# A change to a kernel

A Trainium2 kernel in Tile. Each change is traced through the code before it is run; then its result is given, and at the end why.

## The reference

~~~python
import jax, jax.numpy as jnp
from jax import lax
import numpy as np
D_MODEL = 1024
BATCH = 1
SEQ = 2048
DEPTH = 2
CHUNK = 64
PLE_DIM = 256
N_A = DEPTH // 2
N_B = DEPTH - N_A
POOL_WINDOWS = (2, 4, 8, 16)
N_POOL_GROUPS = len(POOL_WINDOWS)
POOL_GROUP_DIM = D_MODEL // N_POOL_GROUPS
POOL_WMAX = max(POOL_WINDOWS)
SB_HEADS = 16
SB_HEAD_DIM = D_MODEL // SB_HEADS
SB_SCALE = SB_HEAD_DIM ** -0.5
Q_BLOCK = 128
EPS = 1e-6
kernel_name = "yoco_pool_stickbreaking_hybrid"
def rms_norm(x, g):
    xf = x.astype(jnp.float32)
    y = xf * lax.rsqrt(jnp.mean(xf * xf, axis=-1, keepdims=True) + EPS)
    return (y * g.astype(jnp.float32)).astype(x.dtype)
def pool_mixer(h, w_in, w_group, scale, w_out):
    B, S, _ = h.shape
    u, z = jnp.split(h @ w_in, 2, axis=-1)
    u = u.reshape(B, S, N_POOL_GROUPS, POOL_GROUP_DIM)
    uf = u.astype(jnp.float32)
    cs = jnp.cumsum(uf, axis=1)
    cs_ext = jnp.pad(cs, ((0, 0), (POOL_WMAX, 0), (0, 0), (0, 0)))
    pos1 = jnp.arange(1, S + 1)
    means = []
    for g, w in enumerate(POOL_WINDOWS):
        lo = cs_ext[:, POOL_WMAX - w: POOL_WMAX - w + S, g]
        cnt = jnp.minimum(pos1, w).astype(jnp.float32)[None, :, None]
        means.append((cs[:, :, g] - lo) / cnt)
    pooled = (jnp.stack(means, axis=2) - uf).astype(h.dtype)
    mixed = jnp.einsum('bsgc,gcd->bsgd', pooled, w_group).reshape(B, S, D_MODEL) * scale
    return (mixed * jax.nn.silu(z)) @ w_out
def split_heads(t):
    B, S, _ = t.shape
    return t.reshape(B, S, SB_HEADS, SB_HEAD_DIM).transpose(0, 2, 1, 3)
def stick_breaking_attention(q, k, v):
    S = q.shape[2]
    outs = []
    for blk in range(S // Q_BLOCK):
        t0 = blk * Q_BLOCK
        L = t0 + Q_BLOCK
        logits = jnp.einsum('bhtd,bhsd->bhts', q[:, :, t0:L], k[:, :, :L]).astype(jnp.float32) * SB_SCALE
        t_idx = t0 + jnp.arange(Q_BLOCK)[:, None]
        s_idx = jnp.arange(L)[None, :]
        mask = s_idx < t_idx
        log_keep = jnp.where(mask, jax.nn.log_sigmoid(-logits), 0.0)
        later = lax.cumsum(log_keep, axis=log_keep.ndim - 1, reverse=True) - log_keep
        log_a = jax.nn.log_sigmoid(logits) + later
        a = jnp.where(mask, jnp.exp(log_a), 0.0)
        outs.append(jnp.einsum('bhts,bhsd->bhtd', a.astype(v.dtype), v[:, :, :L]))
    return jnp.concatenate(outs, axis=2)
def setup_inputs(seed: int = 0) -> dict:
    key = jax.random.key(seed)
    ks = jax.random.split(key, 20)
    D, C = D_MODEL, POOL_GROUP_DIM
    f32 = jnp.float32
    def nrm(k, shape, fan_in, gain=1.0):
        return jax.random.normal(k, shape, f32) * (gain * fan_in ** -0.5)
    def gain(k, shape):
        return 1.0 + 0.05 * jax.random.normal(k, shape, f32)
    return {
        "x": jax.random.normal(ks[0], (BATCH, SEQ, D), f32),
        "p": jax.random.normal(ks[1], (DEPTH, BATCH, SEQ, PLE_DIM), f32),
        "a_norm": gain(ks[2], (N_A, D)),
        "a_w_in": nrm(ks[3], (N_A, D, 2 * D), D),
        "a_w_group": nrm(ks[4], (N_A, N_POOL_GROUPS, C, C), C),
        "a_scale": gain(ks[5], (N_A, D)),
        "a_w_out": nrm(ks[6], (N_A, D, D), D, 0.5),
        "kv_norm": gain(ks[7], (D,)),
        "w_kv": nrm(ks[8], (D, 2 * D), D),
        "k_norm": gain(ks[9], (SB_HEAD_DIM,)),
        "b_norm": gain(ks[10], (N_B, D)),
        "b_w_in": nrm(ks[11], (N_B, D, 2 * D), D),
        "b_q_norm": gain(ks[12], (N_B, SB_HEAD_DIM)),
        "b_w_out": nrm(ks[13], (N_B, D, D), D, 0.5),
        "ple_w": nrm(ks[14], (DEPTH, PLE_DIM, D), PLE_DIM, 0.5),
        "ple_gate_w": nrm(ks[15], (DEPTH, D, D), D),
    }
def reference(x, p, a_norm, a_w_in, a_w_group, a_scale, a_w_out, kv_norm, w_kv, k_norm,
              b_norm, b_w_in, b_q_norm, b_w_out, ple_w, ple_gate_w):
    B, S, _ = x.shape
    k_sh = v_sh = None
    for i in range(DEPTH):
        if i < N_A:
            h = rms_norm(x, a_norm[i])
            x = x + pool_mixer(h, a_w_in[i], a_w_group[i], a_scale[i], a_w_out[i])
        else:
            j = i - N_A
            if j == 0:
                kv_in = rms_norm(x, kv_norm)
                k_all, v_all = jnp.split(kv_in @ w_kv, 2, axis=-1)
                k_sh = rms_norm(split_heads(k_all), k_norm)
                v_sh = split_heads(v_all)
            h = rms_norm(x, b_norm[j])
            q, z = jnp.split(h @ b_w_in[j], 2, axis=-1)
            q = rms_norm(split_heads(q), b_q_norm[j])
            o = stick_breaking_attention(q, k_sh, v_sh)
            o = o.transpose(0, 2, 1, 3).reshape(B, S, D_MODEL)
            x = x + (o * jax.nn.silu(z)) @ b_w_out[j]
        x = x + (p[i] @ ple_w[i]) * jax.nn.sigmoid(x @ ple_gate_w[i])
    return x
_drawn_inputs = setup_inputs
def setup_inputs(seed=0):
    import zlib
    import numpy as np
    out = dict(_drawn_inputs(seed))
    spreads = {}
    factors = {'a_norm': 3.169,
     'a_scale': 4.426,
     'kv_norm': 6.002,
     'k_norm': 8.0,
     'b_norm': 5.954,
     'b_q_norm': 8.0}
    for name, (base, spread) in spreads.items():
        noise = np.random.default_rng([zlib.crc32(name.encode()), seed]).standard_normal(out[name].shape)
        drawn = base * np.exp(spread * noise) if base else spread * noise
        out[name] = __import__('jax').numpy.asarray(drawn.astype(out[name].dtype))
    for name, factor in factors.items():
        out[name] = (out[name] * factor).astype(out[name].dtype)
    return out
~~~

## The kernel

This version passes the check below.

~~~python
import heapq
from collections import deque
from contextlib import ExitStack
import concourse.bass as bass
import concourse.tile as tile
from concourse import mybir
from concourse._compat import with_exitstack
from concourse.masks import make_identity
F32 = mybir.dt.float32
F32R = mybir.dt.float32r
AF = mybir.ActivationFunctionType
ALU = mybir.AluOpType
AX = mybir.AxisListType
P = 128
D = 1024
S = 2048
KT = D // P
NH = 16
HD = 64
W5 = 512
WB = 256
NSUB = S // W5
EPS = 1e-6
WIN = (2, 4, 8, 16)
HALO = 16
UNITS = 9
LAG_T, LAG_G = 3, 4
def f(ap):
    return ap.bitcast(F32)
@with_exitstack
def trunk_kernel(ctx, tc, x, p, a_norm, wu_t, wz_a, w_group, a_scale, a_w_out, kv_norm, w_kv,
                 k_norm, b_norm, b_w_q, b_w_z, b_q_norm, b_w_out, ple_a, ple_b, gate_a, gate_b, out):
    nc = tc.nc
    V, A, G = nc.vector, nc.scalar, nc.gpsimd
    state = {"solo": True, "boot": True, "hold": False, "turn": 0, "lo": 0}
    class T:
        @staticmethod
        def matmul(*a, **k):
            return held_in_order(nc.tensor.matmul(*a, **k))
        @staticmethod
        def transpose(*a, **k):
            return held_in_order(nc.tensor.transpose(*a, **k))
    def held_in_order(ins):
        return tc.keep_in_program_order(ins) if state["hold"] else ins
    waiting = []
    time = {"now": 0, "seq": 0}
    def after(n, do):
        heapq.heappush(waiting, (time["now"] + n, time["seq"], do))
        time["seq"] += 1
    def store(n, **k):
        after(n, lambda: nc.sync.dma_start(**k))
    def pass_time(n=1):
        time["now"] += n
        while waiting and waiting[0][0] <= time["now"]:
            heapq.heappop(waiting)[2]()
    def timed(gen):
        for _ in gen:
            pass_time()
            yield
    cp = ctx.enter_context(tc.tile_pool(name="cp", bufs=1))
    dram = ctx.enter_context(tc.tile_pool(name="dram", bufs=1, space=bass.MemoryType.DRAM))
    ident = cp.tile([P, P], F32, name="ident")
    make_identity(nc, ident)
    ones = cp.tile([P, 1], F32, name="ones")
    V.memset(ones, 1.0)
    floor = cp.tile([P, W5], F32, name="floor")
    V.memset(floor, 0.0)
    G.affine_select(out=floor[:, W5 - P :], in_=floor[:, W5 - P :], pattern=[[-1, P]], compare_op=ALU.is_gt,
                    fill=1.0, base=0, channel_multiplier=1)
    neghalf = cp.tile([P, 8], F32, name="neghalf")
    V.memset(neghalf, -0.5)
    rcnt = cp.tile([P, 4, HALO], F32, name="rcnt")
    for g, w in enumerate(WIN):
        V.memset(rcnt[:, g, :], 1.0 / w)
        for i in range(w - 1):
            V.memset(rcnt[:, g, i : i + 1], 1.0 / (i + 1))
    g_a = cp.tile([P, KT], F32, name="g_a")
    gains = cp.tile([P, 3 * KT], F32, name="gains")
    g_s, g_b, g_kv = (gains[:, i * KT : (i + 1) * KT] for i in range(3))
    gqk = cp.tile([P, 1], F32, name="gqk")
    gs = cp.tile([P, 2], F32, name="gs")
    halo = [[cp.tile([P, HALO], F32, name=f"halo{o}_{i}") for i in range(2)] for o in range(KT)]
    for o in range(KT):
        V.memset(halo[o][0], 0.0)
    def scratch(name, shape):
        return dram.tile(shape, F32, name=name)
    x2d = [[scratch(f"x2d{s}_{o}", [P, W5]) for o in range(KT)] for s in range(NSUB)]
    zd = [[scratch(f"zd{s}_{o}", [P, W5]) for o in range(KT)] for s in range(NSUB)]
    od = [[scratch(f"od{s}_{o}", [P, 2, W5]) for o in range(KT)] for s in range(NSUB)]
    qd = [[scratch(f"qd{s}_{h}", [2, HD, W5]) for h in range(NH)] for s in range(NSUB)]
    kd = [[scratch(f"kd{s}_{h}", [2, HD, W5]) for h in range(NH)] for s in range(NSUB)]
    vd = [[scratch(f"vd{s}_{b}", [8, P, 4, P]) for b in range(2)] for s in range(NSUB)]
    ve = [[scratch(f"ve{s}_{b}", [4, W5]) for b in range(2)] for s in range(NSUB)]
    pool = ctx.enter_context(tc.tile_pool(name="pool", bufs=2))
    psum = ctx.enter_context(tc.tile_pool(name="psum", bufs=2, space=bass.MemoryType.PSUM))
    def flat(tag, bufs, dt=F32):
        return lambda nm, dt=dt: pool.tile([P, W5], dt, tag=tag, name=nm, bufs=bufs)
    io = flat("io", 4)
    tmp_ = lambda nm: pool.tile([P, HALO + W5], F32, tag="tmp", name=nm, bufs=6)
    tmp = lambda nm: tmp_(nm)[:, 0:W5]
    row = flat("row", 6)
    keyt = flat("kk", 2, F32R)
    valt = flat("vv", 3, F32R)
    qryt = flat("q", 4, F32R)
    ppt = flat("pp", 9)
    pair = lambda nm: pool.tile([P, 2, W5], F32R, tag="act", name=nm, bufs=16)
    t4 = lambda nm: pool.tile([P, 2, W5], F32R, tag="t4", name=nm, bufs=3)
    att = lambda nm: pool.tile([P, 2, W5], F32R, tag="at", name=nm, bufs=3)
    def bank(tag, nm):
        return psum.tile([P, W5], F32, tag=tag, name=nm)
    def dense():
        if not state["solo"]:
            return bank("psd", "psd")
        state["turn"] += 1
        return bank(("psd", "psl", "pso")[state["turn"] % 3], "psd")
    def turned():
        return bank("psa", "pst").rearrange("q (j t) -> q j t", j=4)
    def rsqrt_mean(out_ap, ss, n, tag):
        w = ss.shape[-1]
        ms = pool.tile([P, w], F32, tag=tag + "ms", name="ms")
        G.tensor_scalar(out=ms, in0=ss, scalar1=1.0 / n, scalar2=EPS, op0=ALU.mult, op1=ALU.add)
        G.tensor_tensor(out=out_ap, in0=ms, in1=neghalf[:, 0:w], op=ALU.pow)
    def booted(ins):
        if state["boot"]:
            tc.keep_in_program_order(ins)
    def split(pr, src, lo):
        A.copy(out=pr[:, 0], in_=src)
        lo.tensor_tensor(out=pr[:, 1], in0=src, in1=f(pr[:, 0]), op=ALU.subtract)
    once = {}
    plan = []
    later = []
    wq = {"out": 0, "back": 0, "cap": 1}
    held = deque()
    def put_split(pr, raw, kts, gain):
        if gain is None:
            A.copy(out=pr[:, 0], in_=raw)
            state["lo"] += 1
            (G if state["lo"] % 3 and not state["boot"] else V).tensor_tensor(out=pr[:, 1], in0=raw, in1=f(pr[:, 0]), op=ALU.subtract)
            return
        for i, kt in enumerate(kts):
            g = gain[:, kt : kt + 1]
            booted(A.activation(out=pr[:, 0, i], in_=raw[:, i], func=AF.Identity, scale=g))
            booted(V.scalar_tensor_tensor(out=pr[:, 1, i], in0=raw[:, i], scalar=g, in1=f(pr[:, 0, i]),
                                          op0=ALU.mult, op1=ALU.subtract))
    def unit(key, src, kts, n, gain, keep):
        kk = len(kts)
        pr = pool.tile([P, 2, kk, n], F32R, tag="wpair", name="wpair", bufs=UNITS)
        if key in once:
            nc.sync.dma_start(out=f(pr), in_=once[key])
            return pr, kts
        raw = io("wraw").rearrange("q (k n) -> q k n", k=kk)
        booted(nc.sync.dma_start(out=raw, in_=src[:, kts[0] : kts[-1] + 1]))
        def finish():
            put_split(pr, raw, kts, gain)
            if keep:
                store(70, out=once[key], in_=f(pr))
        if keep:
            once[key] = scratch(f"once{len(once)}", [P, 2, kk, n])
        if state["boot"]:
            later.append(finish)
        else:
            finish()
        return pr, kts
    def pump():
        while wq["out"] < len(plan) and wq["out"] - wq["back"] < wq["cap"]:
            key, src, kts, n, gain, keep = plan[wq["out"]]
            if src is None and (key not in once or wq["out"] < first_chunk):
                return
            held.append(unit(key, src, kts, n, gain, keep))
            wq["out"] += 1
    def take(n):
        pump()
        return [held.popleft() for _ in range(n)]
    def give_back():
        wq["back"] += 1
        pump()
    PAIRS = [(0, 1), (2, 3), (4, 5), (6, 7)]
    def plan_block(nm, src, b, gain=None, keep=False, order=PAIRS):
        for kts in order:
            plan.append(((nm, b, kts), None if src is None else src[b], kts, WB, gain, keep))
    def plan_wide(nm, src, b, gain, keep):
        for kt in range(KT):
            plan.append(((nm, b, kt), src[b], (kt,), W5, gain, keep))
    def plan_kvq(s, b):
        keep = s >= b
        plan_wide("q", b_w_q, b, g_b, keep)
        plan_wide("k", w_kv, b, g_kv, keep)
        plan_wide("v", w_kv, 2 + b, g_kv, keep)
    def plan_group(g):
        plan.append((("wg", g), w_group[g], (0, 1), WB, None, False))
    def plan_post():
        for b in range(4):
            plan_block("bo", b_w_out, b)
        for b in range(4):
            plan_block("bg", gate_b, b)
            plan_block("bl", ple_b, b, order=PAIRS[:1])
    for s in range(NSUB):
        for g in (3, 2, 1, 0):
            if s == 0:
                plan_group(g)
            plan_block("za", wz_a, g, g_a, True)
            plan_block("wf", None, g)
        for b in range(4):
            plan_block("ao", a_w_out, b, keep=True, order=PAIRS[::-1])
        for b in range(4):
            plan_block("ag", gate_a, b, keep=True)
            plan_block("al", ple_a, b, keep=True, order=PAIRS[:1])
        if s:
            plan_kvq(s, 0)
        for b in range(4):
            plan_block("zb", b_w_z, b, g_b, True)
        if not s:
            plan_kvq(s, 0)
        plan_kvq(s, 1)
        if s == 0:
            first_chunk = len(plan)
    for c in range(NSUB):
        plan_post()
    def product(ps, us, acts, c0, back):
        n = len(acts)
        i = 0
        for u, kts in us:
            for e, kt in enumerate(kts):
                hi, lo = (u[:, l, e, c0 : c0 + P] for l in range(2))
                T.matmul(ps, hi, acts[kt][:, 0], start=(i == 0), stop=False)
                yield
                T.matmul(ps, hi, acts[kt][:, 1], start=False, stop=False)
                yield
                i += 1
                T.matmul(ps, lo, acts[kt][:, 0], start=False, stop=(i == n))
                if back and e == len(kts) - 1:
                    give_back()
                yield
    def product2(pss, us, acts):
        n = sum(len(kts) for _, kts in us)
        i = [0, 0]
        for part, back in ((us[:-1], False), (us[-1:], True)):
            for k in range(2):
                for u, kts in part:
                    for e, kt in enumerate(kts):
                        hi, lo = (u[:, l, e, k * P : k * P + P] for l in range(2))
                        T.matmul(pss[k], hi, acts[kt][:, 0], start=(i[k] == 0), stop=False)
                        yield
                        T.matmul(pss[k], hi, acts[kt][:, 1], start=False, stop=False)
                        yield
                        i[k] += 1
                        T.matmul(pss[k], lo, acts[kt][:, 0], start=False, stop=(i[k] == n))
                        yield
        for _ in us:
            give_back()
    maps = {}
    def fold_load(g):
        raws = {}
        for h in range(2):
            for c in range(2):
                raws[c, h] = io("uraw")
                nc.sync.dma_start(out=raws[c, h], in_=wu_t[2 * g + c, :, h * W5 : (h + 1) * W5])
        fold_split(g, raws)
    def fold_split(g, raws):
        parts = maps[g] = {}
        for h in range(2):
            for c in range(2):
                hi, lo = ppt("uh", F32R), ppt("ul", F32R)
                booted(A.copy(out=hi, in_=raws[c, h]))
                booted(V.tensor_tensor(out=lo, in0=raws[c, h], in1=f(hi), op=ALU.subtract))
                parts[c, h] = (hi, lo)
    def fold(g):
        parts = maps.pop(g)
        (wg, _), = take(1)
        for kts in PAIRS:
            ps = dense().rearrange("q (e n) -> q e n", e=2)
            for e, kt in enumerate(kts):
                ks = slice(kt % 4 * P, kt % 4 * P + P)
                for c in range(2):
                    for l, r in ((0, 0), (1, 0), (0, 1)):
                        T.matmul(ps[:, e], parts[c, kt // 4][l][:, ks], wg[:, r, c],
                                 start=(c == 0 and l == r), stop=(c == 1 and r == 1))
                        yield
            pr = pool.tile([P, 2, 2, WB], F32R, tag="wpair", name="wpair", bufs=UNITS)
            for e, kt in enumerate(kts):
                gn = g_a[:, kt : kt + 1]
                booted(A.activation(out=pr[:, 0, e], in_=ps[:, e], func=AF.Identity, scale=gn))
                booted(V.scalar_tensor_tensor(out=pr[:, 1, e], in0=ps[:, e], scalar=gn, in1=f(pr[:, 0, e]),
                                              op0=ALU.mult, op1=ALU.subtract))
            assert plan[wq["out"]][0] == ("wf", g, kts) and wq["out"] - wq["back"] < UNITS
            held.append((pr, kts))
            wq["out"] += 1
            d = once["wf", g, kts] = scratch(f"wf{g}_{kts[0]}", [P, 2, 2, WB])
            store(60, out=d, in_=f(pr))
        give_back()
    def bcast(r, nm):
        ps = turned()
        for j in range(4):
            T.transpose(ps[:, j, :], r[:, j : j + 1].to_broadcast([P, P]), ident)
        rb = pool.tile([P, W5], F32, tag="rb", name="rb" + nm, bufs=2)
        A.copy(out=rb, in_=ps.rearrange("q j t -> q (j t)"))
        return rb
    def token_norm(total, nm):
        ps = turned()
        for j in range(4):
            T.matmul(ps[:, 0, j : j + 1], total[:, j * P : (j + 1) * P], ones, start=True, stop=True)
        return rooted(ps, nm)
    def rooted(ps, nm):
        ss = pool.tile([P, 4], F32, tag="ss" + nm, name="ss")
        A.copy(out=ss, in_=ps[:, 0, 0:4])
        r = pool.tile([P, 4], F32, tag="r" + nm, name="r")
        rsqrt_mean(r, ss, D, nm)
        return r
    def gather_squares(ck, nm, o, src):
        if o == 0:
            ck[nm] = pool.tile([P, W5], F32, tag="acc", name="acc", bufs=1)
            A.activation(out=ck[nm], in_=src, func=AF.Square)
            return
        sq = tmp("sq")
        A.activation(out=sq, in_=src, func=AF.Square)
        G.tensor_tensor(out=ck[nm], in0=ck[nm], in1=sq, op=ALU.add)
    chunk = [{} for _ in range(NSUB)]
    first_x, first_u = [], {}
    def load_first():
        two = [t4("u0") for _ in range(2)]
        for h in range(2):
            for c in range(2):
                first_u[c, h] = f(two[h])[:, c]
                ins = (nc.scalar if c else nc.sync).dma_start(out=first_u[c, h],
                                                             in_=wu_t[6 + c, :, h * W5 : (h + 1) * W5])
                if not c:
                    booted(ins)
            if h == 0:
                pump()
        nc.scalar.dma_start(out=g_a, in_=a_norm)
        for o in range(KT):
            xin = (qryt, ppt, keyt, valt)[(0, 2, 0, 3, 0, 2, 0, 3)[o]]("xin", F32)
            ins = (nc.scalar if o == 1 else nc.sync).dma_start(out=xin, in_=x[o * P : (o + 1) * P, 0:W5])
            if o != 1:
                booted(ins)
            first_x.append(xin)
            if o in (3, 5, 7):
                wq["cap"] += 1
                pump()
        wq["cap"] = UNITS
        pump()
    def cast_first(os):
        for o in os:
            pr = pair("xp")
            booted(A.copy(out=pr[:, 0], in_=first_x[o]))
            booted(V.tensor_tensor(out=pr[:, 1], in0=first_x[o], in1=f(pr[:, 0]), op=ALU.subtract))
            chunk[0].setdefault("x", []).append(pr)
    def square_first(i):
        if i == 0:
            chunk[0]["sums"] = turned()
        sq = tmp("sq")
        booted(A.activation(out=sq, in_=first_x[i], func=AF.Square))
        for j in range(4):
            T.matmul(chunk[0]["sums"][:, 0, j : j + 1], sq[:, j * P : (j + 1) * P], ones,
                     start=(i + j == 0), stop=(i == KT - 1 and j == 3))
    def root_first():
        chunk[0]["r1"] = rooted(chunk[0].pop("sums"), "x")
    def norm_first():
        chunk[0]["rb1"] = bcast(chunk[0].pop("r1"), "x")
    def warm():
        ps = bank("pso", "warm")
        for _ in range(3):
            T.matmul(ps, ident, floor, start=True, stop=True)
    def boot():
        state["hold"] = True
        load_first()
        warm()
        later.pop(0)()
        fold_split(3, first_u)
        run = fold(3)
        def folds(n):
            for _ in range(n):
                next(run, None)
        cast_first(range(4))
        folds(13)
        later.pop(0)()
        cast_first((4, 5))
        later.pop(0)()
        cast_first((6, 7))
        later.pop(0)()
        later.pop(0)()
        folds(36)
        for dst, v in ((g_s, a_scale), (g_b, b_norm), (g_kv, kv_norm), (gs[:, 0:1], k_norm), (gs[:, 1:2], b_q_norm)):
            nc.sync.dma_start(out=dst, in_=v)
        booted(V.scalar_tensor_tensor(out=gqk, in0=gs[:, 1:2], scalar=HD ** -0.5, in1=gs[:, 0:1],
                                      op0=ALU.mult, op1=ALU.mult))
    def prep(s):
        ck = chunk[s]
        ck["x"] = []
        for o in range(KT):
            xin = io("xin")
            nc.sync.dma_start(out=xin, in_=x[o * P : (o + 1) * P, s * W5 : (s + 1) * W5])
            pr = pair("xp")
            split(pr, xin, G)
            ck["x"].append(pr)
            gather_squares(ck, "acc1", o, xin)
            yield
        r = token_norm(ck["acc1"], "x")
        yield
        ck["rb1"] = bcast(r, "x")
        yield
    def silu(ps, rb):
        zr, sg = tmp("zr"), tmp("sg")
        V.tensor_tensor(out=zr, in0=ps, in1=rb, op=ALU.mult)
        A.activation(out=sg, in_=zr, func=AF.Sigmoid)
        G.tensor_tensor(out=zr, in0=zr, in1=sg, op=ALU.mult)
        return zr
    def pooled(s, o, ps, zr):
        ck, g = chunk[s], o // 2
        win = WIN[g]
        ub, us = tmp_("ub"), tmp_("us")
        G.tensor_copy(out=ub[:, 0:HALO], in_=halo[o][s % 2])
        V.tensor_tensor(out=ub[:, HALO:], in0=ps, in1=ck["rb1"], op=ALU.mult)
        G.tensor_copy(out=halo[o][(s + 1) % 2], in_=ub[:, W5 : W5 + HALO])
        cur, lo, sh = ub, 0, 1
        while sh < win:
            lo += sh
            n = HALO + W5 - sh
            V.tensor_tensor(out=us[:, lo:][:, ::-1], in0=cur[:, lo:][:, ::-1], in1=cur[:, lo - sh : n][:, ::-1],
                            op=ALU.add)
            cur, sh = us, sh * 2
        if s == 0:
            t0 = pool.tile([P, HALO], F32, tag="t0", name="t0")
            V.tensor_tensor(out=t0, in0=us[:, HALO : 2 * HALO], in1=rcnt[:, g], op=ALU.mult)
        po = us[:, HALO:]
        V.scalar_tensor_tensor(out=po, in0=po, scalar=1.0 / win, in1=ub[:, HALO:], op0=ALU.mult, op1=ALU.subtract)
        if s == 0:
            V.tensor_tensor(out=po[:, 0:HALO], in0=t0, in1=ub[:, HALO : 2 * HALO], op=ALU.subtract)
        V.scalar_tensor_tensor(out=po, in0=po, scalar=g_s[:, o : o + 1], in1=zr, op0=ALU.mult, op1=ALU.mult)
        pr = pair("mp")
        split(pr, po, G if o > 1 else V)
        ck["m"][o] = pr
    def hooked(gen, hooks):
        for n, _ in enumerate(gen):
            for h in hooks.get(n, ()):
                h()
            yield
    def mixer_first():
        ck = chunk[0]
        ck["m"] = {}
        us = take(4)
        pss = [dense(), dense()]
        yield from product(pss[0], us, ck["x"], 0, 0)
        hooks = {15 + 3 * i: [lambda i=i: square_first(i)] for i in range(3)}
        yield from hooked(product(pss[1], us, ck["x"], P, 1), hooks)
        us = take(4)
        zs = []
        hooks = {3 * i: [lambda i=i: square_first(3 + i)] for i in range(5)}
        hooks[12] += [root_first] + later
        later.clear()
        hooks |= {21: [norm_first], 22: [lambda: zs.extend(silu(ps, ck["rb1"]) for ps in pss)]}
        for k in range(2):
            ps = dense()
            yield from hooked(product(ps, us, ck["x"], k * P, k), {} if k else hooks)
            pooled(0, 6 + k, ps, zs[k])
        state["boot"] = state["hold"] = False
        fold_load(2)
        while later:
            later.pop(0)()
    def mixer(s):
        ck = chunk[s]
        if s == 0:
            yield from mixer_first()
        else:
            ck["m"] = {}
        for g in (3, 2, 1, 0)[s == 0 :]:
            if s == 0:
                yield from fold(g)
            us, zs = take(4), []
            for k in range(2):
                ps = dense()
                yield from product(ps, us, ck["x"], k * P, k)
                zs.append(silu(ps, ck["rb1"]))
            if s == 0 and g:
                fold_load(g - 1)
            us = take(4)
            for k in range(2):
                ps = dense()
                yield from product(ps, us, ck["x"], k * P, k)
                pooled(s, 2 * g + k, ps, zs[k])
    def out_steps(acts, residual):
        res, ahead = [], deque()
        def request(o):
            if o < KT:
                xr = io("xr")
                nc.sync.dma_start(out=xr, in_=residual(o))
                ahead.append(xr)
        request(0)
        request(1)
        for b in range(4):
            us = take(4)
            pss = [dense(), dense()] if b == 0 else []
            if pss:
                yield from product2(pss, us, acts)
            for k in range(2):
                if pss:
                    ps = pss[k]
                else:
                    ps = dense()
                    yield from product(ps, us, acts, k * P, k)
                xr = ahead.popleft()
                request(2 * b + k + 2)
                V.tensor_tensor(out=xr, in0=ps, in1=xr, op=ALU.add)
                pr = pair("x1")
                split(pr, xr, V if k else G)
                res.append(pr)
        return res
    def load_ple(l, c):
        ple = []
        for k in range(2):
            pin = io("pin")
            nc.sync.dma_start(out=pin, in_=p[l, k * P : (k + 1) * P, c * W5 : (c + 1) * W5])
            pr = pair("ple")
            split(pr, pin, V)
            ple.append(pr)
        return ple
    def gate_steps(x1, ple, put, ahead=lambda: None):
        for b in range(4):
            us, ul = take(4), take(1)
            if b == 1:
                ahead()
            pss = [dense(), dense()] if b == 0 else []
            if pss:
                yield from product2(pss, us, x1)
            for k in range(2):
                o = 2 * b + k
                xj = tmp("xj")
                G.tensor_tensor(out=xj, in0=f(x1[o][:, 0]), in1=f(x1[o][:, 1]), op=ALU.add)
                if pss:
                    ps = pss[k]
                else:
                    ps = dense()
                    yield from product(ps, us, x1, k * P, k)
                sg = tmp("sg")
                A.activation(out=sg, in_=ps, func=AF.Sigmoid)
                pl = dense()
                yield from product(pl, ul, ple, k * P, k)
                V.tensor_tensor(out=sg, in0=pl, in1=sg, op=ALU.mult)
                V.tensor_tensor(out=sg, in0=sg, in1=xj, op=ALU.add)
                put(o, sg)
    lag = []
    STEPS = []
    for j in (0, 2):
        STEPS += [(j, kt) for kt in range(4)]
        STEPS += [(j + i, kt + 4 * (1 - i)) for kt in range(4) for i in (1, 0)]
        STEPS += [(j + 1, kt) for kt in range(4, KT)]
    def kvq(s, kind, b):
        ck = chunk[s]
        us = take(KT)
        banks, early = {}, []
        for j, kt in STEPS:
            tk = slice(j * P, (j + 1) * P)
            if kt == 0:
                banks[j] = dense()
            u = us[kt][0]
            for xh, wh in ((0, 0), (1, 0), (0, 1)):
                T.matmul(banks[j], ck["x2"][kt][:, xh, tk], u[:, wh, 0], start=(kt == 0 and xh == wh),
                         stop=(kt == KT - 1 and wh == 1))
                if j == 3 and wh:
                    give_back()
                yield
            if lag and (j, kt) in ((1, 2), (1, 6), (2, 2), (3, 1)):
                lag.pop(0)()
            if kt < KT - 1:
                continue
            done = [(j, banks.pop(j))]
            if "r2" not in ck:
                qs = row("qs")
                A.copy(out=qs, in_=done[0][1])
                early.append((j, qs))
                if j == 0:
                    continue
                ck["r2"] = token_norm(ck["acc2"], "y")
                done = early
            for i, ps in done:
                rj = ck["r2"][:, i : i + 1]
                (valued if kind == "v" else keyed)(s, kind, b, i, ps, rj)
    def valued(s, kind, b, j, ps, rj):
        vr = row("vr")
        A.activation(out=vr, in_=ps, func=AF.Identity, scale=rj)
        vs = tmp("vs")
        before = chunk[s].get("vr") if j else None
        def shift():
            for lo, hi in ((0, 112), (112, P - 1)):
                nc.sync.dma_start(out=vs[lo + 1 : hi + 1], in_=vr[lo:hi])
            if j:
                nc.sync.dma_start(out=vs[0:1], in_=before[P - 1 : P])
            elif s:
                nc.sync.dma_start(out=vs[0:1], in_=ve[s - 1][b][3:4])
            nc.sync.dma_start(out=ve[s][b][j : j + 1], in_=vr[P - 1 : P])
        if not (s or j):
            V.memset(vs[0:1], 0.0)
        chunk[s]["vr"] = vr
        after(12, shift)
        after(40, lambda: differences(s, b, j, vr, vs))
    def differences(s, b, j, vr, vs):
        G.tensor_tensor(out=vs, in0=vs, in1=vr, op=ALU.subtract)
        vs = vs.rearrange("q (h d) -> q h d", d=HD)
        vv = t4("vv").rearrange("q l (h d) -> q (l h d)", d=HD).rearrange("q (h l d) -> q h l d", l=2, d=HD)
        A.copy(out=vv[:, :, 0, :], in_=vs)
        V.tensor_tensor(out=vv[:, :, 1, :], in0=vs, in1=f(vv[:, :, 0, :]), op=ALU.subtract)
        store(16, out=vd[s][b][:, :, j, :].rearrange("h q n -> q h n"),
              in_=f(vv).rearrange("q h e d -> q h (e d)"))
    def keyed(s, kind, b, j, ps, rj):
        qs = row("qs")
        q8 = qs.rearrange("q (h d) -> q h d", d=HD)
        A.activation(out=qs, in_=ps, func=AF.Identity, scale=rj)
        sq = tmp("sqq")
        A.activation(out=sq, in_=qs, func=AF.Square)
        ss = pool.tile([P, 8], F32, tag="ssq", name="ssq")
        V.tensor_reduce(out=ss, in_=sq.rearrange("q (h d) -> q h d", d=HD), op=ALU.add, axis=AX.X)
        rq = pool.tile([P, 8], F32, tag="rq", name="rq")
        rsqrt_mean(rq, ss, HD, "q")
        V.tensor_tensor(out=q8, in0=q8, in1=rq.unsqueeze(2).to_broadcast([P, 8, HD]), op=ALU.mult)
        rows = chunk[s].setdefault((kind, b), [])
        rows.append(qs)
        if j < 3:
            return
        def finish(m):
            pt = turned()
            for i in range(4):
                T.transpose(pt[:, i, :], rows[i][:, m * P : (m + 1) * P], ident)
            pt = pt.rearrange("q j t -> q (j t)")
            hl = t4("hl")
            if kind == "k":
                split(hl, pt, V)
            else:
                A.activation(out=hl[:, 0], in_=pt, func=AF.Identity, scale=gqk)
                V.scalar_tensor_tensor(out=hl[:, 1], in0=pt, scalar=gqk, in1=f(hl[:, 0]),
                                       op0=ALU.mult, op1=ALU.subtract)
            for e in range(2):
                store(18, out=(kd if kind == "k" else qd)[s][8 * b + 2 * m + e].rearrange("l d n -> d l n"),
                      in_=f(hl)[e * HD : (e + 1) * HD])
        for m in range(4):
            lag.append(lambda m=m: finish(m))
    def every(gen, n, side):
        i = 0
        for _ in gen:
            i += 1
            if i % n == 0:
                next(side, None)
            yield
    def put_x2(s):
        ck = chunk[s]
        ck["x2"] = []
        def put(o, t):
            store(12, out=x2d[s][o], in_=t)
            pr = pair("x2")
            split(pr, t, V)
            ck["x2"].append(pr)
            gather_squares(ck, "acc2", o, t)
        return put
    def gate_z(s):
        ck = chunk[s]
        def put(o, zr):
            sg = tmp("sg")
            A.activation(out=sg, in_=zr, func=AF.Sigmoid)
            G.tensor_tensor(out=zr, in0=zr, in1=sg, op=ALU.mult)
            store(20, out=zd[s][o], in_=zr)
        first = []
        if "r2" in ck:
            ck["rb2"] = bcast(ck["r2"], "y")
        else:
            us = take(4)
            pss = [dense(), dense()]
            yield from product2(pss, us, ck["x2"])
            for k in range(2):
                zr = row("zr")
                A.copy(out=zr, in_=pss[k])
                first.append(zr)
            ck["r2"] = token_norm(ck["acc2"], "y")
        for b in range(1 if first else 0, 4):
            us = take(4)
            for k in range(2):
                o = 2 * b + k
                ps = dense()
                for i, _ in enumerate(product(ps, us, ck["x2"], k * P, k)):
                    if first and o == 2 and i == 20:
                        ck["rb2"] = bcast(ck["r2"], "y")
                    if first and o in (2, 3) and i == 21:
                        zr = first[o - 2]
                        V.tensor_tensor(out=zr, in0=zr, in1=ck["rb2"], op=ALU.mult)
                        put(o - 2, zr)
                    yield
                zr = tmp("zr")
                V.tensor_tensor(out=zr, in0=ps, in1=ck["rb2"], op=ALU.mult)
                put(o, zr)
    marks = set()
    def first_part(s):
        ck = chunk[s]
        yield from mixer(s)
        x1 = yield from out_steps(ck["m"], lambda o: x[o * P : (o + 1) * P, s * W5 : (s + 1) * W5])
        ple = load_ple(0, s)
        yield from gate_steps(x1, ple, put_x2(s))
        ck["side"] = prep(s + 1) if s + 1 < NSUB else iter(())
        if not s:
            yield from every(gate_z(s), 48, ck["side"])
        for kind in "qkv":
            yield from every(kvq(s, kind, 0), 48, ck["side"])
        after(60, lambda: marks.add((s, 0)))
        if s:
            yield from every(gate_z(s), 48, ck["side"])
    def second_part(s):
        ck = chunk[s]
        for kind in "qkv":
            if kind == "v" and s + 1 == NSUB:
                load_heads(0, KT)
            yield from every(kvq(s, kind, 1), 96, ck["side"])
        for _ in ck["side"]:
            pass
        after(60, lambda: marks.add((s, 1)))
    heads = {}
    def load_heads(c, n):
        og = heads.setdefault(c, [])
        for h2 in range(len(og), n):
            pr = last.get("pair") if (c, h2) == (NSUB - 1, KT - 1) else None
            if pr is None:
                pr = pair("og")
                nc.sync.dma_start(out=f(pr), in_=od[c][h2])
            og.append(pr)
    def post(c):
        load_heads(c, KT)
        x3 = yield from out_steps(heads[c], lambda o: x2d[c][o])
        ple = load_ple(1, c)
        ahead = (lambda: load_heads(c + 1, 6)) if c + 2 < NSUB else lambda: None
        yield from gate_steps(x3, ple, lambda o, t: store(
            14, out=out[o * P : (o + 1) * P, c * W5 : (c + 1) * W5], in_=t), ahead)
    def stream():
        yield from first_part(0)
        for c in range(NSUB):
            yield from second_part(c)
            if c < NSUB - 1:
                yield from first_part(c + 1)
        for c in range(NSUB - 1):
            yield from post(c)
    kept = []
    def keep(key, src, kts):
        raw = io("kraw").rearrange("q (k n) -> q k n", k=2)
        nc.sync.dma_start(out=raw, in_=src[:, kts[0] : kts[-1] + 1])
        pr = t4("kp").rearrange("q l (k n) -> q l k n", k=2)
        put_split(pr, raw, kts, None)
        d = scratch(f"once{len(once)}", [P, 2, 2, WB])
        store(44, out=d, in_=f(pr))
        once[key] = d
    for b in range(4):
        for kts in PAIRS:
            kept.append((("bo", b, kts), b_w_out[b], kts))
            kept.append((("bg", b, kts), gate_b[b], kts))
        kept.append((("bl", b, PAIRS[0]), ple_b[b], PAIRS[0]))
    def load_q(c, h):
        qa, qb = qryt("qa"), qryt("qb")
        nc.sync.dma_start(out=f(qa), in_=qd[c][h].rearrange("l d n -> (l d) n"))
        left = [0, 1]
        def swap():
            while left:
                l = left.pop()
                A.copy(out=qb[(1 - l) * HD : (2 - l) * HD], in_=qa[l * HD : (l + 1) * HD])
        after(14, swap)
        return qa, qb, swap
    def load_k(kc, h):
        kk = keyt("kk")
        nc.sync.dma_start(out=f(kk), in_=kd[kc][h].rearrange("l d n -> (l d) n"))
        return kk
    def load_v(kc, h):
        vv = valt("vv").rearrange("q (k n) -> q k n", k=4)
        nc.sync.dma_start(out=f(vv), in_=vd[kc][h // 8][h % 8])
        return vv
    def load_ends(c, b):
        en = pool.tile([P, 4, 4], F32, tag="en", name="en")
        for j in range(4):
            nc.sync.dma_start(out=en[:, :, j], in_=ve[c][b][j].rearrange("(m q) -> q m", q=P))
        return en
    last = {}
    ends = {}
    def front(st, j):
        w = (j + 1) * P if st["diag"] else W5
        r0 = W5 - w
        ps = bank("psl", "psl")
        qs = slice(j * P, (j + 1) * P)
        (qa, qb, swap), kk = st["q"], st["k"]
        swap()
        T.matmul(ps[:, :w], qa[:, qs], kk[:, :w], start=True, stop=False)
        T.matmul(ps[:, :w], qb[:, qs], kk[:, :w], start=False, stop=True)
        pp = ppt("pp")
        A.activation(out=pp[:, r0:], in_=ps[:, :w], func=AF.Sigmoid, scale=-1.0)
        def scan():
            least = floor[:, r0:][:, ::-1] if st["diag"] else floor[:, 0:1].to_broadcast([P, w])
            V.tensor_tensor_scan(out=pp[:, r0:][:, ::-1], data0=pp[:, r0:][:, ::-1], data1=least,
                                 initial=1.0 if st["diag"] else st["carry"][j], op0=ALU.mult, op1=ALU.max)
            st["carry"][j] = pp[:, r0 : r0 + 1]
            st["a"].append((pp, r0))
        return scan
    def turn(st, kt):
        j0 = kt if st["diag"] else 0
        pt = bank("psa", "psa")
        for j in range(j0, 4):
            pp, r0 = st["a"][j]
            T.transpose(pt[:, j * P : (j + 1) * P], pp[:, r0 + kt * P : r0 + (kt + 1) * P], ident)
        at = att("at")
        cs = slice(j0 * P, W5)
        A.copy(out=at[:, 0, cs], in_=pt[:, cs])
        st["at"][kt] = at
        return lambda: V.tensor_tensor(out=at[:, 1, cs], in0=pt[:, cs], in1=f(at[:, 0, cs]), op=ALU.subtract)
    def gather(st, kt):
        cs = slice((kt if st["diag"] else 0) * P, W5)
        if st["diag"] and kt == 0:
            st["o"].append(bank("pso", "pso"))
        if st["last"] and kt == 1 and st["h"] % 2:
            st["zt"] = io("zt")
            nc.sync.dma_start(out=st["zt"], in_=zd[st["c"]][st["h"] // 2])
        po, at, vv = st["o"][0], st["at"].pop(kt), st["v"]
        T.matmul(po[:, cs], vv[:, kt, :], at[:, 0, cs], start=(st["diag"] and kt == 0), stop=False)
        T.matmul(po[:, cs], vv[:, kt, :], at[:, 1, cs], start=False, stop=(st["last"] and kt == 3))
        if st["last"] and kt == 3:
            half, os, c, h2 = st["h"] % 2, st["os"], st["c"], st["h"] // 2
            mine, other = slice(half * HD, (half + 1) * HD), slice((1 - half) * HD, (2 - half) * HD)
            A.copy(out=os[mine], in_=po[other])
            V.tensor_tensor(out=os[mine], in0=po[mine], in1=os[mine], op=ALU.add)
            if half:
                gated(c, h2, os, st["zt"])
    def gated(c, h2, os, zt):
        for j in range(4):
            js = slice(j * P, (j + 1) * P)
            A.activation(out=os[:, js], in_=os[:, js], func=AF.Identity, bias=ends[c, h2 // 4][:, h2 % 4, j : j + 1])
        G.tensor_tensor(out=os, in0=os, in1=zt, op=ALU.mult)
        pr = t4("op")
        split(pr, os, G)
        if (c, h2) == (NSUB - 1, KT - 1):
            last["pair"] = pr
        else:
            store(20, out=od[c][h2], in_=f(pr))
    slots = [(c, h, kc) for c in range(NSUB) for h in range(NH) for kc in range(c, -1, -1)]
    active, head = {}, {}
    run = timed(stream())
    def until(mark):
        while mark not in marks:
            next(run)
    def begin(i):
        c, h, kc = slots[i]
        until((c, h // 8))
        if kc == c:
            if h % 8 == 0:
                ends[c, h // 8] = load_ends(c, h // 8)
            os = head["os"] if h % 2 else pool.tile([P, W5], F32, tag="os", name="os", bufs=2)
            head.clear()
            head.update(q=load_q(c, h), carry=[None] * 4, o=[], os=os)
        active[i] = dict(head, c=c, h=h, k=load_k(kc, h), diag=kc == c, last=kc == 0, a=[], at={})
    def begin_v(i):
        c, h, kc = slots[i]
        active[i]["v"] = load_v(kc, h)
    def rate(i):
        c = slots[min(i, len(slots) - 1)][0]
        parts = 66 + (0, 0, -8, -5.5)[c]
        return (parts * 24.0) / (64 * (c + 1) - (5 if c < NSUB - 1 else 0))
    boot()
    until((0, 0))
    state["solo"], state["hold"] = False, True
    begin(0)
    for _ in range(44):
        next(run)
    owed = 0.0
    count = 0
    def fill(share):
        nonlocal owed, count
        owed += share
        while owed >= 1.0:
            next(run, None)
            owed -= 1.0
            count += 1
            if count % 54 == 0 and kept and (1, 1) in marks:
                keep(*kept.pop(0))
    for n in range(2 * len(slots) + LAG_G + 1):
        i, j = divmod(n, 2)
        i2, j2 = divmod(n - LAG_T, 2)
        i3, j3 = divmod(n - LAG_G, 2)
        both = lambda h: (2 * h, 2 * h + 1)
        if 0 <= i3 < len(slots):
            for kt in both(j3):
                gather(active[i3], kt)
            if j3:
                active.pop(i3)
        lows = [turn(active[i2], kt) for kt in both(j2)] if 0 <= i2 < len(slots) else []
        scans = []
        if i < len(slots):
            if j == 0 and i + 1 < len(slots):
                begin(i + 1)
            elif j == 0:
                load_heads(NSUB - 1, 6)
            scans = [front(active[i], jj) for jj in both(j)]
        if j2 == 1 and -1 <= i2 < len(slots) - 1:
            begin_v(i2 + 1)
        for do in lows + scans:
            do()
        fill(2 * rate(i))
    for _ in run:
        pass
    pass_time(100)
    load_heads(NSUB - 1, KT)
    state["solo"], state["hold"] = True, False
    for _ in timed(post(NSUB - 1)):
        pass
    pass_time(100)
    assert not kept and wq["out"] == len(plan)
_OUTS = [((1024, 2048), 'float32')]
def _laid_out(inputs):
    import numpy as np
    def blocks(w, n):
        k, cols = w.shape
        return w.reshape(k // 128, 128, cols // n, n).transpose(2, 1, 0, 3)
    def column(v):
        return v.reshape(-1, 128).T
    a = {k: np.asarray(v) for k, v in inputs.items()}
    a_in, b_in = a["a_w_in"][0], a["b_w_in"][0]
    group = a["a_w_group"][0]
    return {
        "x": a["x"][0].T,
        "p": a["p"][:, 0].transpose(0, 2, 1),
        "a_norm": column(a["a_norm"][0]),
        "wu_t": a_in[:, :1024].T.reshape(8, 128, 1024),
        "wz_a": blocks(a_in[:, 1024:], 256),
        "a_w_group": np.concatenate([blocks(g, 256) for g in group]),
        "a_scale": column(a["a_scale"][0]),
        "a_w_out": blocks(a["a_w_out"][0], 256),
        "kv_norm": column(a["kv_norm"]),
        "w_kv": blocks(a["w_kv"], 512),
        "k_norm": column(np.tile(a["k_norm"], 2)),
        "b_norm": column(a["b_norm"][0]),
        "b_w_q": blocks(b_in[:, :1024], 512),
        "b_w_z": blocks(b_in[:, 1024:], 256),
        "b_q_norm": column(np.tile(a["b_q_norm"][0], 2)),
        "b_w_out": blocks(a["b_w_out"][0], 256),
        "ple_a": blocks(a["ple_w"][0], 256),
        "ple_b": blocks(a["ple_w"][1], 256),
        "gate_a": blocks(a["ple_gate_w"][0], 256),
        "gate_b": blocks(a["ple_gate_w"][1], 256),
    }
def kernel(**inputs):
    import numpy as _np
    import concourse.bacc as _bacc
    import concourse.tile as _tile
    from concourse import mybir as _mybir
    from concourse.bass_utils import run_bass_kernel_spmd as _run
    nc = _bacc.Bacc("TRN2", target_bir_lowering=False, num_devices=1)
    arrays, args = {}, []
    for name, a in _laid_out(inputs).items():
        a = _np.ascontiguousarray(a)
        arrays[f"in_{name}_dram"] = a
        args.append(nc.dram_tensor(f"in_{name}_dram", a.shape, _mybir.dt.from_np(a.dtype), kind="ExternalInput").ap())
    for i, (shape, dtype) in enumerate(_OUTS):
        dt = _mybir.dt.from_np(_np.dtype(dtype))
        args.append(nc.dram_tensor(f"out_{i}_dram", shape, dt, kind="ExternalOutput").ap())
    with _tile.TileContext(nc, schedule_with_timeline_sim=True) as tc:
        trunk_kernel(tc, *args)
    r = _run(nc, [arrays], core_ids=[0])
    got = tuple(r.results[0][f"out_{i}_dram"] for i in range(len(_OUTS)))
    return _np.ascontiguousarray(got[0].T)[None]
~~~

## The check

Each version is built for the chip and then run in the instruction-level simulator with its race detector on. The run must end, and the outputs must be finite and agree with the reference within bounds. A version can fail by a data race, a semaphore race, a deadlock, NaN or inf, wrong values, a read of memory that it has not written, or a refusal by the build. The simulator fills memory that was never written with NaN and refuses most reads of bytes that still belong to an earlier tile. Tile gives a tile its slot at its first write; tiles of one tag take their slots in the order in which the code first writes them, while other ready work may be reordered; a deadlock over slots is found when the kernel is built.

## Change 1, to the kernel above

~~~diff
--- before.py
+++ after.py
@@ -32,7 +32,7 @@
                  k_norm, b_norm, b_w_q, b_w_z, b_q_norm, b_w_out, ple_a, ple_b, gate_a, gate_b, out):
     nc = tc.nc
     V, A, G = nc.vector, nc.scalar, nc.gpsimd
-    state = {"solo": True, "boot": True, "hold": False, "turn": 0, "lo": 0}
+    state = {"solo": True, "boot": True, "hold": False, "turn": 0, "lo": 0, "since": 0, "until": 0, "next": 0}
     class T:
         @staticmethod
         def matmul(*a, **k):
@@ -559,8 +559,10 @@
                 if j == 3 and wh:
                     give_back()
                 yield
-            if lag and (j, kt) in ((1, 2), (1, 6), (2, 2), (3, 1)):
+            calm = state["solo"] or 8 <= state["since"] <= state["until"] - 4
+            if lag and calm and time["now"] >= state["next"]:
                 lag.pop(0)()
+                state["next"] = time["now"] + 9
             if kt < KT - 1:
                 continue
             done = [(j, banks.pop(j))]
@@ -863,7 +865,9 @@
     def fill(share):
         nonlocal owed, count
         owed += share
+        state["since"], state["until"] = 0, int(owed)
         while owed >= 1.0:
+            state["since"] += 1
             next(run, None)
             owed -= 1.0
             count += 1
~~~

### Trace

1. The diff.
   - Hunk 1: adds the integers `since`, `until`, `next` to `state`. No memory is touched.
   - Hunk 2: in `kvq`, the four fixed points at which `lag.pop(0)()` ran become a condition on `calm` and `time["now"]`. Each popped `finish(m)` reads four `row` tiles, writes a `psa` bank and a `t4` tile, and stores into `kd` or `qd`.
   - Hunk 3: `fill` sets `since=0` and `until=int(owed)`, then counts `since` before each `next(run)`.

2. Who empties `lag`? Only `kvq` does. `keyed` appends four closures at j=3. The old points gave four pops per `kvq`: q's ran in k, and k's ran in v. Now the number depends on `8 <= since <= until - 4`. Checks fall once every three yields, 32 per `kvq` of 96 yields.

3. Solo part, `first_part(0)`. `calm` is always true, and pops come at least 9 ticks apart. All four occur in under 40 yields of k, and likewise in v. The later run of 44 yields has since=until=0, but it lies in q of `second_part(0)`, where `lag` is empty. Closed.

4. Fill sizes, `2*rate`:
   - c=0: 3168/59 = 53.695, window 8..49.
   - c=1: 3168/123 = 25.756, window 8..21 or 8..22.
   - c=2: 2784/187 = 14.888, window 8..10 or 8..11.
   - c=3: 2904/256 = 11.34375, so `until` is 11 (empty window, 8..7) or 12 (only since==8).

   In c=2 the window holds at least three consecutive yields, so one check falls in each fill, about six per `kvq`. That is enough for four. In c=3 it is not evident.

5. Does any `kvq` run under c=3? One round of the stream is 288 yields of `second_part` plus 1296 of `first_part` (384+192+240+288+192), 1584 in all. Mark (0,0) comes 60 yields into `second_part(0)`, and 44 more follow, so 104. Fills add 32·53.695 + 64·25.756 + 96·14.888 = 4795.85. At the start of c=3 the stream stands at 104+4795 = 4899, and `second_part(3)` began at 3·1584 = 4752. So 147 of its 288 resumes are done: q is finished and k is 51 in. The rest of k and all of v run under c=3, with a residue of 0.847.

6. Count pops there, with R the resume number in `second_part(3)` and checks at R≡1 mod 3.
   - The q closures are appended at R=97. Fill 104–118 has window 111..114, so a pop at 112.
   - Fill 119–132 has window 126..128, so a pop at 127. Fill 133–147 has window 140..143, so a pop at 142.
   - Under c=3 the fills with `until`=12 are 148–159 (since 8 at R=155, no check), 182–193 (R=189, no check), 216–227 (R=223, a check, fourth pop), 250–261 (R=257, no check) and 284–295 (R=291, past the last check at 289).

   Four pops happen, and all are q's. k's four closures stay in `lag`.

7. Does the late q closure at R=223, inside v, stall the `row` slots? q's four rows are held until then, out of six. k's rows have no traced reader after the `q8` multiply, since k's `finish` is never traced, so their two slots recycle for k j=2 and j=3. The first `vr` comes near R=229. The `psd` banks therefore drain and held PE order is not blocked. No slot cycle.

8. Does something later pop them? `post`, `gate_steps`, `out_steps` and the tail never touch `lag`, and the closing assert tests only `kept` and `wq`. So `kd[3][8]` to `kd[3][15]` get no store.

9. Who reads them? `after(60, ... marks.add((3, 1)))` does not depend on `lag`. For c=3, h=8, kc=3, `begin` passes `until((3, 1))` and `load_k(3, 8)` issues `in_=kd[kc][h]`. That DRAM scratch tile has no writer anywhere in the program. `load_q(3, 8)` is served, since q's four closures ran.

10. Weighing. Slot deadlock closed at step 7, and chunks 0 to 2 still receive their pops. The `kd[3][8..15]` loads lack a writer on every schedule, because this is decided while the program is traced. Any NaN would only follow from that read. The forecast is a read of memory never written, first at `load_k(3, 8)`.

Verdict before the run: it reads memory that it has not written, or goes out of bounds (chance of passing: 4 in 100).

### Result

The version produced NaN or inf.

~~~text
NonfiniteError: kd3_8_349 has 65536 nan elements, 100%
~~~

## Trying a fix

Steps 6, 8 and 9 found this: `kd3_8_349` is `kd[3][8]`, and its 65536 NaN elements are all of 2 × 64 × 512, never stored. One repair is to give every fill of `kvq` under c=3 a window containing a check, while keeping the spacing.

~~~diff
--- before.py
+++ after.py
@@ -560,5 +560,5 @@
                     give_back()
                 yield
-            calm = state["solo"] or 8 <= state["since"] <= state["until"] - 4
+            calm = state["solo"] or min(8, state["until"] - 6) <= state["since"] <= state["until"] - 4
             if lag and calm and time["now"] >= state["next"]:
                 lag.pop(0)()
~~~

Fills of 11 or 12 now have windows 5..7 or 6..8: three consecutive resumes, hence one check each. The last q closure pops at R=154, k's at R=199, 211, 223 and 232, before the last check at 289 and long before `load_k(3, 8)`. Longer fills keep their windows. The remaining risk is slot order: k's four rows live into v, but its first two `vr` tiles have free `row` slots, so no cycle is expected. Chance of passing: 90 in 100.

The patched version passed the check.

The run confirms that the wider window lets every chunk-3 closure be traced; the resumes counted in the forecast were not printed by it, and the patched version was not run on a chip. The patch cures the fault. It gives up part of the distance from the start of a chunk-3 fill, 5 or 6 resumes instead of 8. Only emptying `lag` at the end of `second_part` would not do, by the same count (not run): q's four rows stay held to resume 223 and k's rows to the end, so k's j=2 row finds none of the six slots free. Its `psd` bank then cannot drain, and v's j=0 products, which precede the pop at 223 in the held tensor order, wait for that bank: a slot deadlock.

## Why change 1 failed

The rule is that a scratch tile needs a writer in the program before its read; it comes from the code and from the NaN that fills unwritten memory. Before the change, the four fixed `(j, kt)` points popped q's four closures in k and k's four in v, whatever the fill size. A chip would be harmed too (not run): the program holds no write of those keys, so attention would use stale DRAM bytes.

The trace in hindsight. The forecast was right in cause and place, though the checker reported NaN rather than refusing the unwritten read. Steps 6 and 8 decided it; the pops at 112, 127, 142 and 223 recount correctly.

Step 3 is false in "it lies in q of `second_part(0)`, where `lag` is empty". The 44 yields are resumes 61 to 104, and q has 96 yields, so 8 fall in k, with four closures waiting from resume 97. `until` is 0 there, so they only wait, in the patched version as well.

Step 4's "window 8..49" omits the fills with `until` = 54, whose window is 8..50; this is harmless.

Step 7's slot argument is consistent with a run that reached this read.

To carry over. When deferred work moves from fixed points to a timing condition, count for the smallest fill how many checks meet the condition, and find what drains the leftovers before the mark that lets readers start.
